# A change to a kernel

A Trainium2 kernel in raw Bass. Each change is traced through the code before it is run; then its result is given, and at the end why.

## The inputs

From the reference program:

~~~python
D_MODEL = 1024
BATCH = 1
SEQ = 512
DEPTH = 2
DEC_BATCH = 1
DEC_SEQ = 32
PAST_LEN = 256
CHUNK = 64
HEAD_DIM = 64
H_A = 8
H_B = 4
H_C = 16
D_A = H_A * HEAD_DIM
D_B = H_B * 2 * HEAD_DIM
D_C = H_C * HEAD_DIM
IN_AB = 3 * D_A + 3 * D_B
IN_C = 3 * D_C + H_C
A_LEFT_CHUNKS = 8
A_PAST = A_LEFT_CHUNKS * CHUNK
A_BAND = A_PAST + CHUNK
REL_CLIP = 128
D_FF = 2816
N_SUB = 3
MACARON_W = 0.5
Q_BLOCK = 128
EPS = 1e-6
NEG_INF = -1e30
FORGET_BIAS_INIT = 3.0
ATTN_SCALE = HEAD_DIM ** -0.5
kernel_name = 'hybrid_chunk_stream_encoder_step'
_drawn_inputs = setup_inputs
def setup_inputs(seed: int = 0) -> dict:
    key = jax.random.key(seed)
    ks = jax.random.split(key, 32)
    n_even = (DEPTH + 1) // 2
    n_odd = DEPTH // 2
    a_win = min(A_PAST, PAST_LEN)
    def nrm(k, shape, s):
        return jax.random.normal(k, shape, jnp.float32) * s
    return {
        'x_prompt': nrm(ks[0], (BATCH, SEQ, D_MODEL), 1.0),
        'x_sample': nrm(ks[1], (DEC_BATCH, DEC_SEQ, D_MODEL), 1.0),
        'c_prompt': nrm(ks[2], (BATCH, D_MODEL), 1.0),
        'c_sample': nrm(ks[3], (DEC_BATCH, D_MODEL), 1.0),
        'cache_a_k': nrm(ks[4], (n_even, DEC_BATCH, a_win, H_A, HEAD_DIM), 1.0),
        'cache_a_v': nrm(ks[5], (n_even, DEC_BATCH, a_win, H_A, HEAD_DIM), 1.0),
        'cache_b_k': nrm(ks[6], (n_even, DEC_BATCH, PAST_LEN, H_B, 2 * HEAD_DIM), 1.0),
        'cache_b_v': nrm(ks[7], (n_even, DEC_BATCH, PAST_LEN, H_B, 2 * HEAD_DIM), 1.0),
        'cache_c_k': nrm(ks[8], (n_odd, DEC_BATCH, PAST_LEN, H_C, HEAD_DIM), 1.0),
        'cache_c_v': nrm(ks[9], (n_odd, DEC_BATCH, PAST_LEN, H_C, HEAD_DIM), 1.0),
        'cache_c_logf': jax.nn.log_sigmoid(FORGET_BIAS_INIT + nrm(ks[10], (n_odd, DEC_BATCH, PAST_LEN, H_C), 1.0)),
        'w_ada': nrm(ks[11], (DEPTH, D_MODEL, 3 * N_SUB * D_MODEL), 0.1 * D_MODEL ** -0.5),
        'b_ada': nrm(ks[12], (DEPTH, 3 * N_SUB * D_MODEL), 0.02),
        'norm_pre': 1.0 + nrm(ks[13], (DEPTH, N_SUB, D_MODEL), 0.05),
        'norm_post': 1.0 + nrm(ks[14], (DEPTH, N_SUB, D_MODEL), 0.05),
        'ffn_w_gate': nrm(ks[15], (DEPTH, 2, D_MODEL, D_FF), D_MODEL ** -0.5),
        'ffn_w_up': nrm(ks[16], (DEPTH, 2, D_MODEL, D_FF), D_MODEL ** -0.5),
        'ffn_w_down': nrm(ks[17], (DEPTH, 2, D_FF, D_MODEL), D_FF ** -0.5),
        'w_in_ab': nrm(ks[18], (n_even, D_MODEL, IN_AB), D_MODEL ** -0.5),
        'w_out_ab': nrm(ks[19], (n_even, D_A + D_B, D_MODEL), (D_A + D_B) ** -0.5),
        'relpos_a': nrm(ks[20], (n_even, H_A, 2 * REL_CLIP + 1), 0.2),
        'lambda_b': nrm(ks[21], (n_even, 4, HEAD_DIM), 0.1),
        'subln_b': 1.0 + nrm(ks[22], (n_even, 2 * HEAD_DIM), 0.05),
        'w_in_c': nrm(ks[23], (n_odd, D_MODEL, IN_C), D_MODEL ** -0.5),
        'b_f': FORGET_BIAS_INIT + nrm(ks[24], (n_odd, H_C), 0.5),
        'w_out_c': nrm(ks[25], (n_odd, D_C, D_MODEL), D_C ** -0.5),
    }
def setup_inputs(seed=0):
    import zlib
    import numpy as np
    out = dict(_drawn_inputs(seed))
    spreads = {}
    factors = {'relpos_a': 2.927}
    for name, (base, spread) in spreads.items():
        noise = np.random.default_rng([zlib.crc32(name.encode()), seed]).standard_normal(out[name].shape)
        drawn = base * np.exp(spread * noise) if base else spread * noise
        out[name] = __import__('jax').numpy.asarray(drawn.astype(out[name].dtype))
    for name, factor in factors.items():
        out[name] = (out[name] * factor).astype(out[name].dtype)
    return out
~~~

## The kernel

This version passes the check below. Parts that the changes do not touch are left out, as marked.

~~~python
from contextlib import ExitStack
import numpy as np
import concourse.bass as bass
from concourse import mybir
F32 = mybir.dt.float32
F32R = mybir.dt.float32r
I32 = mybir.dt.int32
ALU = mybir.AluOpType
ACT = mybir.ActivationFunctionType
AX = mybir.AxisListType
P = 128
DM = 1024
KT = DM // P
SEQ, DEC, PAST = 512, 32, 256
TOK = SEQ + DEC
HALF = TOK // 2
NG = 4
GT = HALF // NG
QT = SEQ // P
D_FF = 2816
FT = D_FF // P
HD = 64
# ... lines 23 to 29 left out
KIND = ["ffn", "ab", "ffn", "ffn", "c", "ffn"]
# ... lines 31 to 40 left out
DCH = ((0, 8), (8, 7), (15, 7))
ONCE = {"ffn": 6, "ab": 2, "c": 2}
POOL_X = [(6, 7)] * 6
APART = {"ffn": (7,), "ab": (6, 7), "c": (6, 7)}
NORM_V = [(0, 1)] * 5 + [(0, 1, 2, 3)]
# ... lines 46 to 52 stand in the diff
           5: {4: 34, 8: 35}}
DN_JOBS = {0: {4 * i: 12 + i for i in range(4)}, 2: {5 * i: 22 + i for i in range(3)},
           3: {5 * i: 31 + i for i in range(3)}, 5: {}}
JOB_ORDER = list(START) + list(range(4, NJOB))
JOB_POS = {n: i for i, n in enumerate(JOB_ORDER)}
# ... lines 58 to 67 left out
class Plan:
    def __init__(self):
        self.units = {}
        self.order = []
# ... lines 72 to 79 left out
    def load(self, name, tiles, split=True, hl=None, behind=None):
        slot = len(self.order) % NRAW
# ... lines 82 to 85 left out
        if split:
            u["idx"] = self.splits
            self.splits += 1
            if hl is None:
# ... lines 90 to 177 left out
def program(nc, ins, outs):
# ... lines 179 to 196 left out
    rel_scratch = nc.dram_tensor("rel_scratch", (8, P, 384), F32, kind="Internal").ap()
    dec_scratch = nc.dram_tensor("decay_scratch", (16, SEQ + PAST + DEC), F32, kind="Internal").ap()
# ... lines 199 to 212 left out
    with ExitStack() as ctx:
        def sem(name):
            return ctx.enter_context(nc.semaphore(name))
        cursor = [((nc.sbuf_base + 63) // 64) * 64]
        def sb_at(name, shape, dt, offset):
            return nc.alloc_sbuf_tensor_at(name, shape, dt, offset=offset)
        def size(shape):
            return int(np.prod(shape[1:])) * 4
        def sb(name, shape, dt=F32):
            t = sb_at(name, shape, dt, cursor[0])
            cursor[0] += (size(shape) + 31) // 32 * 32
# ... lines 224 to 227 left out
        x = sb("x", [P, KT, TOK])
        h_at = cursor[0]
        h_hi = sb("h_hi", [P, KT, TOK], F32R)
        lo_at = cursor[0]
        h_lo = sb("h_lo", [P, KT, TOK], F32R)
        y = sb_at("y", [P, KT, TOK], F32, h_at)
        pre = sb_at("pre", [P, KT, TOK], F32, lo_at)
        work = sb("work", [P, 2, TOK])
        sums_at = cursor[0]
        sums = sb("sums", [P, 2, 3, HALF])
        xy = sb("xy", [P, TOK])
        mean_c = sb("mean_c", [P, 2, GT])
        acc_at = cursor[0]
        acc = sb("acc", [P, 2, JOB])
        rstd = sb_at("rstd", [P, 2, HALF], F32, acc_at)
        root = sb_at("root", [P, 2, 2, GT], F32, acc_at + size([1, 2, HALF]))
        q_c = sb_at("q_c", [P, 2, GT], F32, acc_at + size([1, 2, HALF]) + size([1, 2, 2, GT]))
        assert size([1, 2, HALF]) + size([1, 6, GT]) <= size([1, 2, JOB])
        ident = sb("ident", [P, P])
# ... lines 247 to 261 left out
        row_inv = sb("row_inv", [P, 10])
# ... lines 263 to 268 left out
        union = cursor[0]
        act_hi = sb("act_hi", [P, FT, TOK], F32R)
        act_lo = sb("act_lo", [P, FT, TOK], F32R)
        end = cursor[0]
# ... lines 273 to 275 left out
        def slots(kind, n, at, cols=P):
            for i in range(n):
                hl = sb_at(f"{kind}_slot{i}", [P, 2, KT, cols], F32R, at + i * size([1, 2, KT, cols]))
# ... lines 279 to 313 left out
        cursor[0] = union
# ... lines 315 to 317 left out
        kT = sb("kT", [P, 2, TOK])
# ... lines 319 to 323 left out
        ckT = sb("ckT", [P, 2, PAST])
# ... lines 325 to 334 left out
        cursor[0] = mixer_top
# ... lines 336 to 349 left out
        ps_s = ctx.enter_context(nc.psum_tensor("ps_s", [P, 2, 512], F32))
        ps_t = ctx.enter_context(nc.psum_tensor("ps_t", [P, 512], F32))
        ps_o = ctx.enter_context(nc.psum_tensor("ps_o", [P, 512], F32))
        def pair(a):
# ... lines 354 to 432 left out
        s_ps = sem("s_ps")
        s_added = sem("s_added")
        s_maxed = sem("s_maxed")
        exp_done = sem("exp_done")
        inv_done = sem("inv_done")
        comb_half = sem("comb_half")
        comb_done = sem("comb_done")
        pv_done = sem("pv_done")
        o_read = sem("o_read")
        ot_ps = sem("ot_ps")
        inv_out = sem("inv_out")
        o_hi_done = sem("o_hi_done")
        o_lo_done = sem("o_lo_done")
        b_sq_done = sem("b_sq_done")
        b_std = sem("b_std")
        b_inv = sem("b_inv")
        b_scaled = sem("b_scaled")
        rel_done = sem("rel_done")
        rel_dram = sem("rel_dram")
# ... lines 452 to 468 left out
        def mixer_counts(kind):
            c = [dict(s=0, tr=0, pv=0, ot=0, inv=0, comb=0) for _ in range(10)]
            for st in range(9):
                n = dict(c[st])
                k = who(kind, st - 1)
                if st >= 1:
                    n["s"] += 10
                    n["tr"] += 5 if k == "b" else 10
                    n["pv"] += 5
                    n["ot"] += 0 if k == "b" else 5
                    n["inv"] += 0 if k == "b" else 5
# ... lines 480 to 489 left out
        off["c"]["ot"] += 8
        class Stage:
            def __init__(self, kind, st):
                self.kind, self.st = kind, st
                self.j = 1 if kind == "ab" else 4
                self.att = who(kind, st - 1) if st >= 1 else None
                self.par = (st - 1) % 2 if st >= 1 else None
                self.new = st % 2 if st < 8 else None
# ... lines 498 to 500 left out
                self.order = [(t, hh) for t in (3, 2, 1, 0, QT) for hh in (0, 1)]
            def at(self, key):
                return off[self.kind][key] + counts[self.kind][self.st][key]
# ... lines 504 to 510 left out
        def stages(emit, kind, after_first=None):
            emit(Stage(kind, 0))
            if after_first is not None:
# ... lines 514 to 520 left out
        def split_next(half_split, st, s):
            if st.new is not None and s >= 0 and s % 4 < 2 and s < 10:
                u = st.unit(s // 4 + 1) if s < 8 else next_unit(st)
                if u is not None:
                    half_split(u, s % 4)
        def tr_plan(st):
            lag = 3 if st.att == "b" else 2
            found = []
            for s in range(STEPS + 2):
# ... lines 530 to 537 stand in the diff
        def by_vector(n):
            return n % 2 == 0
        def copies_to(n):
            return sum(by_vector(q) == by_vector(n) for q in range(n + 1))
        nat_order = [(a, t) for t in (0, 1) for a in (0, 1)] + [(a, t) for t in (2, 3, QT) for a in (0, 1)]
        def keys(t):
# ... lines 544 to 549 stand in the diff
            return ("d", j, m, 2) if KIND[j] == "ffn" else ("o", j, m)
        def out_total(j):
            return 2 * KT * (j + 1)
        def rstd_at(j, a, n):
            return 2 + 4 * j + 2 * a + n if j + 1 < NSUB else 2 + 4 * j + a + n
# ... lines 555 to 562 left out
        def adds(j, a, m):
            before = sum(2 * (KT - 1 - len(APART[k])) for k in KIND[:j])
            order = item_order(KIND[j])
            return before + sum(0 < q < APART[KIND[j]][0] for q, _ in order[:order.index((m, a)) + 1])
        def slot_before(j, a, m):
            order = item_order(KIND[j])
            return order[order.index((m, a)) - 2]
# ... lines 570 to 577 left out
        def columns(halves):
            return slice(halves[0] * HALF, (halves[-1] + 1) * HALF)
        def gate_out(i, up):
            f, halves = items_gu[i]
            return pair(int(up)) if len(halves) == 2 else bank(2 * int(up) + i % 2)
# ... lines 583 to 586 left out
        def _(sp):
            def slot_free(u):
                if u["prev"] is None:
# ... lines 590 to 595 left out
            def load(name, src, cols=P):
# ... lines 597 to 600 left out
                sp.dma_start(raw[:, u["slot"], 0:u["tiles"], 0:cols], src).then_inc(raw_in[u["slot"]], 16)
# ... lines 602 to 609 left out
            turn = [0]
            sp.dma_start(c_rows[0:8, :], c_prompt.rearrange("g (k p) -> (g k) p", p=P)).then_inc(const_in, 16)
            sp.dma_start(c_rows[8:16, :], c_sample.rearrange("g (k p) -> (g k) p", p=P)).then_inc(const_in, 16)
            for k, src in enumerate((norm_pre, norm_post)):
                sp.dma_start(norm_rows[48 * k:48 * k + 48, :],
                             src.rearrange("l s (k p) -> (l s k) p", p=P)).then_inc(const_in, 16)
# ... lines 616 to 627 left out
            for j, kind in enumerate(KIND):
                if kind == "ffn":
                    for f in range(FT):
# ... lines 631 to 635 left out
                        if j == 0 and f == 3:
                            sp.wait_ge(rel_dram, 32)
                            sp.dma_start(rel_scratch[:, :, :], rel_rows.rearrange("h (o n) -> h o n", o=1)
                                         .broadcast_to([8, P, 384])).then_inc(rel_spread, 16)
# ... lines 640 to 643 left out
                else:
                    if kind == "c":
                        load(("f", j), wfl_d, 16)
                    for st in range(8):
# ... lines 648 to 652 left out
                        if kind == "ab" and st == 0:
                            sp.wait_ge(rel_spread, 16)
                            sp.wait_ge(unit_done, ws.after(("d", 0, 7, 2)))
                            for hd in range(8):
                                src = bass.AP(rel_scratch.tensor, 384 * P * hd + P - 1, [[384 - 1, P], [1, 2 * P]])
                                sp.dma_start(rel_bias[:, hd, :], src).then_inc(rel_loaded, 16)
# ... lines 659 to 669 left out
            for par in range(2):
                sp.wait_ge(kv_stored[par], 64 * 8)
            sp.wait_ge(lf_stored, 32)
        @block.gpsimd
        def _(pool):
            nc.gpsimd.memset(silu_pad[:], 0.0).then_inc(silu_zero, 1)
            nc.gpsimd.memset(ident[:], 0.0).then_inc(pool_const, 1)
# ... lines 677 to 688 left out
            for g in range(2):
                pool.wait_ge(pool_const, 12 + g)
                nc.gpsimd.memset(sel[HD * g:HD * g + HD, g:g + 1], 1.0).then_inc(pool_const, 1)
            pool.wait_ge(pool_const, 14)
            pool.dma_start(lam_in[:].rearrange("p a d -> p (a d)"),
                           lambda_b[0].rearrange("(o a) d -> o (a d)", o=1).broadcast_to([P, 4 * HD])).then_inc(lam_landed, 16)
            pool.dma_start(sub_g[:], subln_b[0:1, :].broadcast_to([P, P])).then_inc(lam_landed, 16)
# ... lines 696 to 765 left out
            def kv(st):
                if st.st < 8:
                    n = who(st.kind, st.st)
                    pool.wait_ge(pv_done, st.at("pv"))
                    settle(pool)
                    pool.dma_start(ck_nat[:, st.new], cache_in[n][0][st.tile_of(0)]).then_inc(cache_k[st.new], 16)
                    pool.dma_start(cv_nat[:, st.new], cache_in[n][1][st.tile_of(0)]).then_inc(cache_v[st.new], 16)
                    if n == "c":
# ... lines 774 to 777 left out
                        for hh in range(2):
                            pool.dma_start(dk_b[:, st.new, hh, :],
                                           dec_rows[2 * st.tile_of(0) + hh].broadcast_to([P, SEQ + PAST + DEC])
                                           ).then_inc(dk_in[st.new], 16)
                    pool.wait_ge(tr_out, st.at("tr") + (counts[st.kind][st.st + 1]["tr"] - counts[st.kind][st.st]["tr"]))
                    settle(pool)
                    for src, (dp, ds) in zip((k_nat, v_nat), kv_out[n]):
                        pool.dma_start(dp[st.tile_of(0)], src[:, st.new, 0:QT, :]).then_inc(kv_stored[st.new], 16)
                        pool.dma_start(ds[st.tile_of(0)], src[0:DEC, st.new, QT, :]).then_inc(kv_stored[st.new], 16)
# ... lines 787 to 810 left out
        def _(pe):
# ... lines 812 to 979 left out
            def project(j, kind):
# ... lines 981 to 983 left out
                for part, group in enumerate(groups_of):
                    for i, (name, halves) in enumerate(group):
# ... lines 986 to 1000 left out
                        src = (act_hi, act_lo) if kind == "ffn" else (o_hi, o_lo)
# ... lines 1002 to 1016 left out
            nc.tensor.transpose(ps_s[:, 0, 16:112], norm_rows[:], ident[0:96, 0:96]).then_inc(const_tr, 1)
            nc.tensor.transpose(ps_s[:, 1, 0:72], ada_rows[:, 0, :], ident[0:72, 0:72])
            nc.tensor.transpose(ps_s[:, 1, 72:144], ada_rows[:, 1, :], ident[0:72, 0:72]).then_inc(const_tr, 1)
            pe.wait_ge(x_in, 32)
            for m in range(KT):
# ... lines 1022 to 1025 left out
                nc.tensor.transpose(lin[:, 2 * (m % 2) + 1, 0:DEC], x_nat[0:DEC, QT, m * P:(m + 1) * P],
                                    ident[0:DEC, 0:DEC]).then_inc(xt_ps, 1)
# ... lines 1028 to 1046 left out
            def stage(st):
                order = st.order
                att = st.att
# ... lines 1050 to 1068 left out
                def turn(i):
                    new, base = st.new, st.at("tr")
                    if st.st == 0 and i == 0:
                        pe.wait_ge(pre_done, 2 * KT * (st.j + 1))
                    if i == 0:
                        pe.wait_ge(kv_evac, evs + 1)
                        src = kT[:, new, :]
                    elif i == 1:
                        pe.wait_ge(kv_evac, evs + 2)
                        src = vT[:, :]
                    n = tr_plan(st).index((i, "turn"))
                    if turn_bank(st, i) is ps_t:
                        wait_tr(base + (1 if st.st == 0 and i == 2 else n))
                    if i < 2:
                        for t in range(QT):
                            m = nc.tensor.transpose(turn_bank(st, i)[:, t * P:(t + 1) * P], src[:, t * P:(t + 1) * P],
                                                    ident[:])
                    else:
                        pe.wait_ge(cache_k[new], 16 * (st.same_new + 1))
                        nc.tensor.transpose(ps_t[0:DEC, 0:P], kT[:, new, SEQ:TOK], ident[:])
                        nc.tensor.transpose(ps_t[0:DEC, P:2 * P], vT[:, SEQ:TOK], ident[:])
                        for c in range(2):
                            m = nc.tensor.transpose(ps_t[:, (2 + c) * P:(3 + c) * P], ck_nat[:, new, c, :], ident[:])
                    m.then_inc(tr_ps, 1)
                def wait_tr(n):
                    pe.wait_ge(tr_out, n)
                def scores(j):
                    t, hh = order[j]
                    par, r = st.par, rows(order[j][0])
                    hs = slice(HD * hh, HD * hh + HD)
                    q0 = t * P if t < QT else SEQ
                    if j == 0:
                        pe.wait_ge(kv_evac, evs)
# ... lines 1102 to 1118 stand in the diff
                    t = order[j][0]
                    slot = (j - 1 if att == "b" else j) % PSLOTS
                    if att == "b":
                        pe.wait_ge(comb_done, st.at("comb") + q + 1)
                    else:
                        pe.wait_ge(exp_done, st.at("s") + j + 1)
                    wait_tr(st.at("tr") + tr_plan(st).index((j + lag, "probs")))
                    if t == QT:
                        settle(pe)
                    if t < QT:
                        for b in range(t + 1):
                            m = nc.tensor.transpose(ps_t[:, b * P:(b + 1) * P], probs[:, slot, b * P:(b + 1) * P], ident[:])
                    else:
                        for b in range(2):
                            nc.tensor.transpose(ps_t[:, b * P:b * P + DEC], probs[0:DEC, slot, b * P:(b + 1) * P],
                                                ident[0:DEC, 0:DEC])
                        m = nc.tensor.transpose(ps_t[0:DEC, 2 * P:2 * P + DEC], probs[0:DEC, slot, PAST:PAST + DEC],
                                                ident[0:DEC, 0:DEC])
                    m.then_inc(tr_ps, 1)
                def values(j, q):
                    t, hh = order[j]
                    r, par = rows(t), st.par
                    pe.wait_ge(tr_out, st.at("tr") + tr_plan(st).index((j + lag, "probs")) + 1)
                    if q >= 1:
                        pe.wait_ge(o_read, st.at("pv") + q)
                    if t == QT:
                        pe.wait_ge(cache_v[par], 16 * (st.same_att + 1))
                    out = ps_o[0:r, (q % 2) * P:(q % 2) * P + P]
                    n = t + 1 if t < QT else 3
                    for b in range(n):
                        if t < QT:
                            lhs, rhs = probsT[:, q % 2, b, :], v_nat[:, par, b, :]
                        elif b < 2:
                            lhs, rhs = probsT[:, q % 2, b, 0:DEC], cv_nat[:, par, b, :]
                        else:
# ... lines 1154 to 1164 stand in the diff
                    blocks = t + 1 if t < QT else 3
                    for b in range(blocks):
                        for hh in (0, 1):
                            hs = slice(HD * hh, HD * hh + HD)
                            if t < QT:
                                lhs, rhs = v_nat[:, par, b, hs], probsT[:, hh, b, :]
                            elif b < 2:
                                lhs, rhs = cv_nat[:, par, b, hs], probsT[:, hh, b, 0:DEC]
                            else:
# ... lines 1174 to 1186 stand in the diff
                        pe.wait_ge(kv_evac, evs)
                    else:
                        pe.wait_ge(o_lo_done, 20 + 2 * hd)
                    for t in range(QT):
                        m = nc.tensor.transpose(out[:, t * P:(t + 1) * P], b_nat[:, hd, t, :], ident[:])
                    m.then_inc(ot_ps, 1)
                    nc.tensor.transpose(out_dec, b_nat[0:DEC, hd, QT, :], ident[0:DEC, 0:DEC]).then_inc(ot_ps, 1)
                if st.st == 0:
                    head(st.j, st.kind)
                    if st.kind == "c":
                        pe.wait_ge(var_done, 2 * st.j + 2)
                        pe.wait_ge(fl_in, 32)
                        for t in range(2):
                            m = nc.tensor.transpose(ps_s[0:16, 0, t * P:(t + 1) * P], clf_nat[:, t, :], ident[:])
                        m.then_inc(fl_ps, 1)
                    for i in range(3):
                        turn(i)
                    return
                for s in range(STEPS + 2):
                    if st.new is not None and s < LIN_STEPS:
                        lin_chunk(s, 0)
                        lin_chunk(s, 1)
                    if st.st == 8:
                        for m, k in OUT_PART[st.kind].get(s, ()):
                            if k == 0:
                                pe.wait_ge(kv_evac, evs)
                            if k == OUT_LAST[st.kind]:
                                pe.wait_ge(o_lo_done, st.at("ot"))
                            if k > OUT_LAST[st.kind]:
                                pe.wait_ge(o_lo_done, st.at("ot") + 2 * (k - OUT_LAST[st.kind]))
                            out_part(st.j, m, k)
                    j = s - lag
                    if 0 <= j < 10 and (att != "b" or j % 2):
                        transpose_probs(j, j // 2 if att == "b" else j)
                    j = s - lag - 1
# ... lines 1222 to 1233 stand in the diff
                        turn_normed(3, ps_s[:, 0, :], ps_s[:, 1, 0:DEC])
            for j, kind in enumerate(KIND):
                if kind == "ffn":
                    if j == 0:
# ... lines 1238 to 1241 left out
                else:
                    def turn_forget():
                        pe.wait_ge(fl_done, FL_DECAY)
                        for t in range(QT + 1):
                            m = nc.tensor.transpose(ps_s[0:rows(t), 0, 16 * t:16 * t + 16],
                                                    logf[:, t * P:t * P + rows(t)], ident[0:16, 0:16])
                        m.then_inc(fl_ps, 1)
                        for t in range(QT + 1):
                            t0 = t * P if t < QT else SEQ + PAST
                            m = nc.tensor.transpose(ps_s[0:rows(t), 1, 16 * t:16 * t + 16],
                                                    decay[:, t0:t0 + rows(t)], ident[0:16, 0:16])
# ... lines 1253 to 1255 left out
                    pe.wait_ge(o_lo_done, off["c"]["ot"] if kind == "ab" else off["c"]["ot"] + 40)
# ... lines 1257 to 1260 left out
            for n, (a, t) in enumerate(nat_order):
# ... lines 1262 to 1269 left out
                for k in range(4):
                    m = nc.tensor.transpose(lin[0:rows(t), n % 4, k * P:(k + 1) * P],
                                            x[:, 4 * a + k, t * P:t * P + rows(t)], ident[:])
                m.then_inc(nat_ps, 1)
        @block.scalar
        def _(act):
# ... lines 1276 to 1292 left out
            def take(j, m, a):
# ... lines 1294 to 1296 left out
                src = bank(2 * (m % 2) + a)
# ... lines 1298 to 1471 left out
            def project_mixer(j, kind):
                act.wait_ge(s_ps, off["c"]["s"] * (1 if kind == "ab" else 2))
                act.wait_ge(pv_done, off["c"]["pv"] + (40 if kind == "c" else 0))
                for par in range(2):
                    act.wait_ge(kv_stored[par], 256 * (1 + (kind == "c")))
# ... lines 1477 to 1495 left out
            nc.scalar.activation(silu_c[:].rearrange("p k g -> p g k"),
                                 ps_s[:, 0, 0:16].rearrange("p (g k) -> p g k", g=2), ACT.Silu).then_inc(silu_c_done, 1)
# ... lines 1498 to 1500 left out
            nc.scalar.activation(silu_first[:, 0:2], ps_s[:, 0, 0:16:KT], ACT.Silu).then_inc(silu_c_done, 1)
# ... lines 1502 to 1539 left out
            def stage(st):
                order, att = st.order, st.att
                plan_t = tr_plan(st)
                def evac(k, a=None):
                    halves = (0, 1) if a is None else (a,)
                    act.wait_ge(unit_done, ws.count[("q", st.j, st.st, k), halves[-1]])
                    dst = (kT[:, st.new, :], vT[:], qT[:, st.new, :])[k]
                    src = pair((0, 1, 0)[k]) if a is None else bank((0, 2, 3)[k])
                    nc.scalar.activation(two(dst) if a is None else dst[:, half(a)], src, ACT.Copy,
                                         scale=HD ** -0.5 if k == 2 else 1.0).then_inc(kv_evac, 1)
                def empty_turn(i):
                    n = plan_t.index((i, "turn"))
                    act.wait_ge(tr_ps, st.at("tr") + n + 1)
                    if i < 2:
                        if i == 0:
                            act.wait_ge(kv_stored[st.new], 64 * st.same_new)
                        dst = (v_nat if i else k_nat)[:, st.new, 0:QT, :].rearrange("p t n -> p (t n)")
                        nc.scalar.activation(dst, turn_bank(st, i)[:, :], ACT.Copy).then_inc(tr_out, 1)
                    else:
                        nc.scalar.activation(k_nat[0:DEC, st.new, QT, :], ps_t[0:DEC, 0:P], ACT.Copy)
                        nc.scalar.activation(v_nat[0:DEC, st.new, QT, :], ps_t[0:DEC, P:2 * P], ACT.Copy)
                        nc.scalar.activation(ckT[:, st.new, :], ps_t[:, 2 * P:4 * P], ACT.Copy).then_inc(tr_out, 1)
                def empty_probs(j, q, lag):
                    t = order[j][0]
                    act.wait_ge(tr_ps, st.at("tr") + plan_t.index((j + lag, "probs")) + 1)
                    if q >= 2:
                        act.wait_ge(pv_done, st.at("pv") + (q - 1 if att == "b" else q // 2))
# ... lines 1567 to 1575 left out
                def exps(j):
                    t = order[j][0]
                    r, n = rows(t), keys(t)
                    act.wait_ge(s_maxed, st.at("s") + j + 1)
                    nc.scalar.activation(probs[0:r, j % PSLOTS, 0:n], probs[0:r, j % PSLOTS, 0:n], ACT.Exp,
                                         bias=neg_max[0:r, j:j + 1], accum_out=row_sum[0:r, j:j + 1])\
                        .then_inc(exp_done, 1)
                def inv_copy(q):
                    r = rows(order[2 * q][0])
                    act.wait_ge(ot_ps, st.at("ot") + q + 1)
                    nc.scalar.activation(inv_t[:, q % 2, 0:r], ps_o[:, (2 + q % 2) * P:(2 + q % 2) * P + r], ACT.Copy)\
                        .then_inc(inv_out, 1)
                def out_hi(q):
                    t = order[2 * q][0]
                    r = rows(t)
                    act.wait_ge(o_read, st.at("pv") + q + 1)
                    nc.scalar.activation(o_hi[:, st.tile_of(-1), t * P:t * P + r], o_nat[:, q % 2, 0:r], ACT.Copy)\
                        .then_inc(o_hi_done, 1)
                def b_square(q):
                    t = order[2 * q][0]
                    r = rows(t)
                    act.wait_ge(o_read, st.at("pv") + q + 1)
# ... lines 1598 to 1600 left out
                if st.st == 0:
                    first_stage(st, evac, empty_turn)
                    return
                lag = 3 if att == "b" else 2
                if st.kind == "ab" and st.st == 7:
                    b_root(0, 3)
                for s in range(STEPS + 2):
                    if att == "b" and st.st == 8 and s in (0, 2, 4):
                        normed_hi(s // 2, lin[:, 2, :], lin[:, 3, 0:DEC])
# ... lines 1610 to 1618 stand in the diff
                    if st.st == 8 and s == 11:
                        act.wait_ge(s_ps, st.at("s") + 10)
                        split(("o", st.j, 3))
                    j = s - lag - 2
                    if att != "b" and 0 <= j < 10 and j % 2:
                        out_hi(j // 2)
                    j = s - lag - 1
                    if att != "b" and 0 <= j < 10 and j % 2:
                        inv_copy(j // 2)
                    j = s - lag
                    if 0 <= j < 10 and (att != "b" or j % 2):
                        empty_probs(j, j // 2 if att == "b" else j, lag)
# ... lines 1631 to 1638 stand in the diff
            def b_root(h0, h1):
                act.wait_ge(b_sq_done, 5 * h1)
                act.wait_ge(b_inv, 1)
                heads = b_sq[:, h0:h1, :].rearrange("p h t -> p (h t)")
                nc.scalar.activation(heads, heads, ACT.Sqrt, scale=1.0 / P, bias=eps[:, 0:1]).then_inc(b_std, 1)
            def normed_hi(hd, src, src_dec):
                act.wait_ge(ot_ps, 20 + 2 * hd + 1)
                nc.scalar.activation(o_hi[:, 4 + hd, 0:SEQ], src, ACT.Copy).then_inc(o_hi_done, 1)
                act.wait_ge(ot_ps, 20 + 2 * hd + 2)
                nc.scalar.activation(o_hi[:, 4 + hd, SEQ:TOK], src_dec, ACT.Copy).then_inc(o_hi_done, 1)
            def empty_forget():
                for n, (dst, k) in enumerate(((lf_nat, 0), (dqT, 1))):
                    act.wait_ge(fl_ps, 2 + n)
                    nc.scalar.activation(dst[:, 0:QT, :], ps_s[:, k, 0:64].rearrange("p (t h) -> p t h", h=16),
                                         ACT.Copy).then_inc(fl_act, 1)
                    nc.scalar.activation(dst[0:DEC, QT, :], ps_s[0:DEC, k, 64:80], ACT.Copy).then_inc(fl_act, 1)
            for j, kind in enumerate(KIND):
# ... lines 1656 to 1658 left out
                else:
                    stages(stage, kind, empty_forget if kind == "c" else None)
                    if kind == "ab":
                        b_root(3, 4)
                        normed_hi(3, ps_s[:, 0, :], ps_s[:, 1, 0:DEC])
                    project_mixer(j, kind)
            for n, (a, t) in enumerate(nat_order):
                if not by_vector(n):
                    act.wait_ge(nat_ps, n + 1)
                    nc.scalar.activation(x_nat[0:rows(t), t, a * 512:a * 512 + 512], lin[0:rows(t), n % 4, :], ACT.Copy)\
                        .then_inc(nat_a, 1)
        @block.vector
        def _(dve):
# ... lines 1672 to 1678 left out
            def half_split(u, part):
# ... lines 1680 to 1684 left out
                t = slice(4 * part, 4 * part + 4)
# ... lines 1686 to 1712 left out
            def fold(nth):
                dve.wait_ge(acc_step, 16 * nth + 16)
                step(nc.vector.tensor_tensor(acc[0:HD, 0, :], acc[0:HD, 0, :], acc[HD:P, 0, :], ALU.add))
                nc.vector.tensor_tensor(acc[HD:P, 0, :], acc[0:HD, 1, :], acc[HD:P, 1, :], ALU.add).then_inc(acc_folded, 1)
            def coefs(n):
                j, kind, tiles = coef_of(n)
                par = j % 2
# ... lines 1720 to 1724 left out
                src = job_cols(n).rearrange("p (k g) -> p k g", g=2)
                if kind == 0:
                    nc.vector.tensor_tensor(co_shift[:, par, tiles, :], src, bias, ALU.add).then_inc(job_coef, 1)
# ... lines 1728 to 1992 left out
            nc.vector.tensor_copy(norms[:].rearrange("p a s k -> p (a s k)"), ps_s[:, 0, 16:112]).then_inc(vec_const, 1)
            dve.wait_ge(const_tr, 2)
            nc.vector.tensor_copy(ada_b[:].rearrange("p l f -> p (l f)"), ps_s[:, 1, 0:144]).then_inc(vec_const, 1)
# ... lines 1996 to 1999 left out
            for m in range(KT + 1):
                if m < KT:
                    dve.wait_ge(xt_ps, m + 1)
                    nc.vector.tensor_copy(x[:, m, 0:SEQ], lin[:, 2 * (m % 2), :])
                    nc.vector.tensor_copy(x[:, m, SEQ:TOK], lin[:, 2 * (m % 2) + 1, 0:DEC]).then_inc(x_copied, 1)
# ... lines 2005 to 2024 left out
            nc.vector.tensor_copy(rel_rev[:, 0:P - 1], rel_in[:, 2 * REL:2 * REL + 1].broadcast_to([8, P - 1]))\
# ... lines 2026 to 2044 left out
            def first_stage(st):
# ... lines 2046 to 2048 left out
                else:
# ... lines 2050 to 2053 left out
                    step(nc.vector.memset(rel_bias[0:HD, :, 2 * P - HD:2 * P], NEG))
                    step(nc.vector.tensor_copy(dist[:], dist_i[:]))
                    step(nc.vector.scalar_tensor_tensor(dist[:], dist[:], -1.0, dist[:], ALU.mult, ALU.max))
                    step(nc.vector.memset(dist[0:HD, SEQ - HD:SEQ], 1e35))
                    nc.vector.memset(b_sq[:], 1.0).then_inc(b_inv, 1)
                    dve.wait_ge(b_inv, 1)
                split(("q", j, 1, 0))
            def stage(st):
                order, att = st.order, st.att
                lag = 3 if att == "b" else 2
                def add_bias(j):
# ... lines 2065 to 2071 stand in the diff
                        dve.wait_ge(tr_ps, st.at("tr") + tr_plan(st).index((at, "probs")) + 1)
                    if att == "a":
                        hd = 2 * st.tile_of(-1) + hh
                        near = 2 * P if 0 < t < QT else P if t == 0 else P + DEC
                        if n > near:
                            nc.vector.tensor_scalar(dst[:, 0:n - near], src[:, 0:n - near], rel_bias[0:r, hd, 0:1],
                                                    None, ALU.add)
                        lo = 0 if t else P
                        i = nc.vector.tensor_tensor(dst[:, n - near:n], src[:, n - near:n],
                                                    rel_bias[0:r, hd, lo:lo + near], ALU.add)
                    elif att == "b":
                        d0 = SEQ - P - (t * P if t < QT else PAST)
                        i = nc.vector.scalar_tensor_tensor(dst[:, 0:n], dist[0:r, d0:d0 + n],
                                                           neg_slope[0:r, bass.ds(st.tile_of(-1), 1)],
                                                           src[:, 0:n], ALU.mult, ALU.add)
                    else:
                        hd = 2 * st.tile_of(-1) + hh
                        k0 = 0 if t < QT else SEQ
                        if j == 0:
                            dve.wait_ge(dk_in[st.par], 32 * (st.same_att - 3))
                        i = nc.vector.scalar_tensor_tensor(dst[:, 0:n], src[:, 0:n], dqT[0:r, t, bass.ds(hd, 1)],
                                                           dk_b[0:r, st.par, hh, k0:k0 + n], ALU.add, ALU.subtract)
                    i.then_inc(s_added, 1)
                    dve.wait_ge(s_added, st.at("s") + j + 1)
                    if att == "c":
                        nc.vector.tensor_tensor(dst[:, n - r:n], dst[:, n - r:n], causal[0:r, 0:r], ALU.add)\
                            .then_inc(masked, 1)
                        dve.wait_ge(masked, st.at("s") - off["c"]["s"] + j + 1)
                    nc.vector.tensor_reduce(neg_max[0:r, j:j + 1], dst[:, 0:n], AX.X, ALU.max, negate=True)\
                        .then_inc(s_maxed, 1)
                def invert(j):
                    r = rows(order[j][0])
                    dve.wait_ge(exp_done, st.at("s") + j + 1)
                    nc.vector.reciprocal(row_inv[0:r, j:j + 1], row_sum[0:r, j:j + 1]).then_inc(inv_done, 1)
                def combine(q):
                    t = order[2 * q][0]
                    r, n = rows(t), keys(t)
                    a, b = (2 * q) % PSLOTS, (2 * q + 1) % PSLOTS
                    dve.wait_ge(inv_done, st.at("s") + 2 * q + 2)
                    nc.vector.tensor_scalar(probs[0:r, b, 0:n], probs[0:r, b, 0:n], row_inv[0:r, 2 * q + 1:2 * q + 2],
                                            lam[0:r, 7:8], ALU.mult, ALU.mult).then_inc(comb_half, 1)
                    dve.wait_ge(comb_half, st.at("comb") + q + 1)
                    nc.vector.scalar_tensor_tensor(probs[0:r, a, 0:n], probs[0:r, a, 0:n], row_inv[0:r, 2 * q:2 * q + 1],
                                                   probs[0:r, b, 0:n], ALU.mult, ALU.add).then_inc(comb_done, 1)
                def take(q):
                    t = order[2 * q][0]
                    r = rows(t)
                    if att == "b":
                        dve.wait_ge(pv_done, st.at("pv") + q + 1)
                        nc.vector.tensor_copy(b_nat[0:r, st.tile_of(-1), t, :], ps_o[0:r, (q % 2) * P:(q % 2) * P + P])\
                            .then_inc(o_read, 1)
                        return
                    dve.wait_ge(inv_out, st.at("inv") + q + 1)
                    nc.vector.tensor_tensor(o_nat[:, q % 2, 0:r], ps_o[:, (q % 2) * P:(q % 2) * P + r],
                                            inv_t[:, q % 2, 0:r], ALU.mult).then_inc(o_read, 1)
                def out_lo(q):
                    t = order[2 * q][0]
                    r = rows(t)
                    dve.wait_ge(o_hi_done, st.at("ot") + q + 1)
                    c = slice(t * P, t * P + r)
# ... lines 2132 to 2136 left out
                lag = 3 if att == "b" else 2
                for s in range(STEPS + 2):
# ... lines 2139 to 2141 left out
                    if 0 <= j < 10:
                        invert(j)
                        if att == "b" and j % 2:
                            combine(j // 2)
                    j = s - lag - 2
                    if att != "b" and 0 <= j < 10 and j % 2:
# ... lines 2148 to 2174 left out
            def normed_lo(hd, src, src_dec):
                dve.wait_ge(o_hi_done, 20 + 2 * hd + 1)
                nc.vector.tensor_tensor(o_lo[:, 4 + hd, 0:SEQ], src, o_hi[:, 4 + hd, 0:SEQ].bitcast(F32),
                                        ALU.subtract).then_inc(o_lo_done, 1)
                dve.wait_ge(o_hi_done, 20 + 2 * hd + 2)
# ... lines 2180 to 2243 left out
def kernel(**inputs):
# ... lines 2245 to 2248 left out
    for name in _INS:
        a = np.ascontiguousarray(inputs[name])
        arrays[f"in_{name}"] = a
        ins.append(nc.dram_tensor(f"in_{name}", a.shape, mybir.dt.from_np(a.dtype), kind="ExternalInput").ap())
# ... lines 2253 to 2256 left out
~~~

## The check

Each version is built for the chip and then run in the instruction-level simulator with its race detector on. The run must end, and the outputs must be finite and agree with the reference within bounds. A version can fail by a data race, a semaphore race, a deadlock, NaN or inf, wrong values, a read of memory that it has not written, or a refusal by the build. The simulator fills memory that was never written with NaN and refuses most reads of bytes that still belong to an earlier tile. The race detector takes semaphore waits and drains, with what follows from them, as order. Queue order serves between TensorE's matmuls and transposes, except in the row-tile case below; on another engine it does not order a compute instruction's write after an earlier compute instruction's read, whatever the distance. It also counts as data races, when nothing orders them, two engines on one PSUM bank and 32-partition quadrant, reads included; two matmuls from different row tiles of one tiling mode into one bank and quadrant; and two Pool instructions in which different Q7 cores both read or both write the same 16 partitions, the cores being counted from each operand's start partition. A wait on an engine's compute instruction covers its earlier compute instructions. Most reads of SBUF or PSUM bytes last written under another tensor's name are refused, padding included.

## Change 1, to the kernel above

~~~diff
--- before.py
+++ after.py
@@ -46,7 +46,8 @@
 FL_DECAY = 15
 STEPS = 14
 LIN_STEPS = 12
-TURN_STEPS = (4, 8, 11)
+SCORE_STEPS = {0: 2, 2: 2, 4: 4, 8: 2}
+TURN_STEPS = {"a": (4, 8, 11), "c": (4, 8, 11), "b": (5, 9, 11), None: (4, 8, 11)}
 GU_JOBS = {0: {f: 4 + i for i, f in enumerate((4, 6, 8, 10, 12, 14, 16, 18))},
            2: {f: 16 + i for i, f in enumerate((4, 7, 10, 13, 16, 19))},
            3: {f: 25 + i for i, f in enumerate((4, 7, 10, 13, 16, 19))},
@@ -530,8 +531,8 @@
                 j = s - lag
                 if st.att is not None and 0 <= j < 10 and (st.att != "b" or j % 2):
                     found.append((s, "probs"))
-                if st.new is not None and s in TURN_STEPS:
-                    found.append((TURN_STEPS.index(s), "turn"))
+                if st.new is not None and s in TURN_STEPS[st.att]:
+                    found.append((TURN_STEPS[st.att].index(s), "turn"))
             return found
         def turn_bank(st, i):
             return ps_o if st.st == 0 and i == 1 else ps_t
@@ -544,6 +545,9 @@
             return (t + 1) * P if t < QT else PAST + DEC
         def rows(t):
             return P if t < QT else DEC
+        def score_bank(j, t):
+            at = keys(1) if t == 0 else 0
+            return ps_s[0:rows(t), j % 2, at:at + keys(t)]
         def last_before(j, m, a):
             return 2 * KT * j + item_order(KIND[j]).index((m, a))
         def item_unit(j, m):
@@ -1102,17 +1106,18 @@
                         pe.wait_ge(tr_out, st.at("tr"))
                         pe.wait_ge(rstd_done, 2 * st.j)
                         pe.wait_ge(y_norm_v, y_norms(st.j, 0, -1)[1])
-                    if j >= 2:
+                    if j >= 2 and t != 0:
                         pe.wait_ge(s_added, st.at("s") + j - 1)
                     lhs = qT[hs, par, q0:q0 + r]
                     if t == QT:
                         settle(pe)
                     if t < QT:
-                        m = nc.tensor.matmul(ps_s[0:r, j % 2, 0:keys(t)], lhs, kT[hs, par, 0:keys(t)],
+                        m = nc.tensor.matmul(score_bank(j, t), lhs, kT[hs, par, 0:keys(t)],
                                              start=True, stop=True)
                     else:
-                        nc.tensor.matmul(ps_s[0:r, j % 2, 0:PAST], lhs, ckT[hs, par, :], start=True, stop=True)
-                        m = nc.tensor.matmul(ps_s[0:r, j % 2, PAST:PAST + DEC], lhs, kT[hs, par, SEQ:TOK],
+                        out = score_bank(j, t)
+                        nc.tensor.matmul(out[:, 0:PAST], lhs, ckT[hs, par, :], start=True, stop=True)
+                        m = nc.tensor.matmul(out[:, PAST:PAST + DEC], lhs, kT[hs, par, SEQ:TOK],
                                              start=True, stop=True)
                     m.then_inc(s_ps, 1)
                 def transpose_probs(j, q):
@@ -1154,11 +1159,18 @@
                             lhs, rhs = probsT[0:DEC, q % 2, b, 0:DEC], v_nat[0:DEC, par, QT, :]
                         m = nc.tensor.matmul(out, lhs, rhs, start=b == 0, stop=b == n - 1)
                     m.then_inc(pv_done, 1)
+                def turn_inverse(n):
+                    t = order[2 * n][0]
+                    r = rows(t)
+                    pe.wait_ge(inv_done, st.at("s") + 2 * n + 2)
+                    pe.wait_ge(o_read, st.at("pv") + n)
+                    wide = row_inv[0:r, 2 * n:2 * n + 2].rearrange("p (h o) -> p h o", o=1).broadcast_to([r, 2, HD])
+                    nc.tensor.transpose(ps_o[:, (2 + n % 2) * P:(2 + n % 2) * P + r], wide, ident[0:r, 0:r])\
+                        .then_inc(ot_ps, 1)
                 def pair_values(n):
                     t = order[2 * n][0]
                     r, par = rows(t), st.par
                     pe.wait_ge(tr_out, st.at("tr") + tr_plan(st).index((2 * n + 1 + lag, "probs")) + 1)
-                    pe.wait_ge(o_read, st.at("pv") + n)
                     if t == QT:
                         pe.wait_ge(cache_v[par], 16 * (st.same_att + 1))
                     c = slice((n % 2) * P, (n % 2) * P + r)
@@ -1174,13 +1186,6 @@
                                 lhs, rhs = v_nat[0:DEC, par, QT, hs], probsT[0:DEC, hh, b, 0:DEC]
                             m = nc.tensor.matmul(ps_o[hs, c], lhs, rhs, start=b == 0, stop=b == blocks - 1)
                     m.then_inc(pv_done, 1)
-                    pe.wait_ge(inv_done, st.at("s") + 2 * n + 2)
-                    c = slice((2 + n % 2) * P, (2 + n % 2) * P + r)
-                    for hh in (0, 1):
-                        m = nc.tensor.matmul(ps_o[HD * hh:HD * hh + HD, c],
-                                             row_inv[0:r, 2 * n + hh:2 * n + hh + 1].broadcast_to([r, HD]),
-                                             ident[0:r, 0:r], start=True, stop=True)
-                    m.then_inc(ot_ps, 1)
                 def turn_normed(hd, out, out_dec):
                     pe.wait_ge(b_scaled, hd + 1)
                     if hd == 0:
@@ -1222,12 +1227,13 @@
                     if att == "b" and 0 <= j < 10 and j % 2:
                         values(j, j // 2)
                     if att != "b" and 0 <= j < 10 and j % 2:
+                        turn_inverse(j // 2)
                         pair_values(j // 2)
-                    if s < 10 and s % 2 == 0:
-                        scores(s)
-                        scores(s + 1)
-                    if st.new is not None and s in TURN_STEPS:
-                        turn(TURN_STEPS.index(s))
+                    if s in SCORE_STEPS:
+                        for i in range(SCORE_STEPS[s]):
+                            scores(s + i)
+                    if st.new is not None and s in TURN_STEPS[att]:
+                        turn(TURN_STEPS[att].index(s))
                     if att == "b" and st.st == 8 and s in (0, 2, 4):
                         turn_normed(s // 2, lin[:, 2, :], lin[:, 3, 0:DEC])
                     if att == "b" and st.st == 8 and s == STEPS + 1:
@@ -1610,9 +1616,11 @@
                     if att == "b" and st.st == 8 and s == 13:
                         nc.scalar.activation(b_warm[:, 0:1], eps[:, 0:1], ACT.Sqrt)
                     if st.new is not None:
+                        if s == 12 and att == "b":
+                            empty_turn(2)
                         if s in (4, 8, 12):
                             evac(s // 4 - 1)
-                        if s == 12:
+                        if s == 12 and att != "b":
                             empty_turn(2)
                     if st.st == 8 and s in (3, 6):
                         split(("o", st.j, s // 3))
@@ -1631,8 +1639,8 @@
                     j = s - lag - 2
                     if 0 <= j < 10 and j % 2 and att == "b":
                         b_square(j // 2)
-                    if st.new is not None and s in TURN_STEPS[0:2]:
-                        empty_turn(TURN_STEPS.index(s))
+                    if st.new is not None and s in TURN_STEPS[att][0:2]:
+                        empty_turn(TURN_STEPS[att].index(s))
                     if s < 10:
                         exps(s)
                     split_next(half_split, st, s)
@@ -2065,7 +2073,7 @@
                     t, hh = order[j]
                     r, n = rows(t), keys(t)
                     dst = probs[0:r, j % PSLOTS, :]
-                    src = ps_s[0:r, j % 2, :]
+                    src = score_bank(j, t)
                     dve.wait_ge(s_ps, st.at("s") + j + 1)
                     if j >= PSLOTS and (att != "b" or j % 2 == 0):
                         at = j - PSLOTS + lag + (att == "b")
~~~

### Trace

1. The hunks, in order.
 - Constants: `SCORE_STEPS` is added, and `TURN_STEPS` becomes a table keyed by attention kind.
 - `tr_plan`: turn positions are taken per kind, which sets `tr_ps`/`tr_out` indices.
 - `score_bank(j, t)`: a view of `ps_s`; t = 0 is moved to columns 256:384.
 - `scores`: the `s_added` wait is skipped for t = 0, and the outputs use `score_bank`.
 - `turn_inverse`: new, a transpose of broadcast `row_inv` into `ps_o`, incrementing `ot_ps`.
 - `pair_values`: loses its `o_read` wait and its trailing `row_inv` matmuls with their `inv_done` wait.
 - PE loop: `turn_inverse` now precedes `pair_values`; scores are issued 2, 2, 4, 2 at steps 0, 2, 4, 8.
 - ACT loop: `empty_turn(2)` comes before `evac(2)` for kind b; turn steps are per kind.
 - DVE `add_bias`: `src` becomes `score_bank(j, t)`.

2. Score indices. `order` runs t = 3, 2, 1, 0, QT with two heads each: j = 0,1 have t = 3; 2,3 t = 2; 4,5 t = 1; 6,7 t = 0; 8,9 QT. Step 0 issues 0,1; step 2 issues 2,3; step 4 issues 4,5,6,7; step 8 issues 8,9. All ten are issued, in order, so `s_ps` still rises one per score. At t = 1, `keys` is 256, so score 4 writes bank 0 columns 0:256 and score 6 writes bank 0 columns 256:384. The bytes are disjoint and stay inside the 512 floats of one bank. The source of `add_bias` matches, and its slices `0:n` with n = 128 fit the view.

3. Is progress preserved? In step 4, `scores(4)` waits for `s_added` base+3 and `scores(5)` for base+4. Adds 2 and 3 need only scores 2 and 3, issued in step 2. In step 8, `scores(8)` waits for base+7 and `scores(9)` for base+8, supplied by adds of scores issued in step 4. The left-out `PSLOTS` can gate those adds on `tr_ps`; its value is not visible, so no more is claimed there. No cycle appears from the printed score waits.

4. Is the missing wait of scores 6 and 7 harmless because the columns differ? `ps_s` is `[P, 2, 512]` F32, 2 KiB per index, so `j % 2` selects one whole bank. `add_bias(4)` waits for `s_ps` base+5 and then VectorE reads bank 0 columns 0:256 on 128 partitions. `scores(6)` writes bank 0 on the same 128 partitions. Its last `s_added` wait is the one inherited from `scores(5)`, base+4, meaning adds 0 to 3 are done. Add 4 raises the count to base+5, which nothing before `scores(6)` requires. The read of add 4 waits only for base+5 of `s_ps`, whereas score 6 gives base+7. Neither access is ordered after the other. The Trainium skill's PSUM page states that collisions go by bank and quadrant, disjoint columns included. In stage 8 of kind c, bank 1 has the same situation with add 5 and `scores(7)`. Add 4 against score 6 is unordered in every attending stage.

5. Could another PE wait in step 4 cover add 4? Besides the `lin_chunk` or `out_part` calls, whose `lo_done` and `kv_evac` waits do not cover add 4, the items before the scores are `transpose_probs` of j ≤ 2 and the value work of pair 0. They wait on exponentials or combinations of earlier scores and on `inv_done` base+2. Step 4 issues the four scores consecutively, with no wait between `scores(5)` and `scores(6)`. The `tr_ps` wait inside `add_bias`, where it applies, delays add 4 behind earlier PE transposes, never behind score 6. The question of step 4 stays open as a fault.

6. `turn_inverse(n)` legality: `row_inv[0:r, 2n:2n+2]` broadcasts to r × 2 × 64, giving a 128 × r output: rows 0:64 hold head 0's inverse and rows 64:128 head 1's, the same layout as the removed matmuls. At n = 4, r = 32 and `ident[0:32, 0:32]` matches. `inv_done` base+2n+2 covers both columns. Its `o_read` wait for pv+n precedes `pair_values(n)` in the queue, so the removed wait is retained for both.

7. What did the old position of the `ot_ps` increment carry? Formerly `ot_ps` came after the value matmuls, so a wait on it covered them. `inv_copy(q)` waits only for `ot_ps` ot+q+1, and `take(q)` for kinds a and c waits only for `inv_out` inv+q+1. Trip n = 0: PE issues `turn_inverse(0)` with the increment, then `pair_values(0)`. ScalarE may read `ps_o` columns 256:384 while TensorE writes columns 0:128 of that same bank. `inv_out` then releases `take(0)`, which reads columns 0:128 with no `pv_done` wait.

8. Does something else put `pair_values(0)` before `take(0)`? `pair_values(0)` waits on `tr_out`, which only delays it. PE program order gives `ot_ps` no coverage of later instructions. On VectorE, `take` of kind b waits on `pv_done`, but the a/c branch prints no such wait. Lines 2139 to 2153 around the calls are partly left out, but `take` itself is printed whole and unchanged, so the direct read-after-write has no visible order at trips n = 1, 3 and 4; at n = 0 `add_bias(4)` comes first and waits for score 4, issued behind `pair_values(0)`. A middle trip n = 1 has it with columns 128:256, and the last trip n = 4 with 32 columns. A read before the matmul would give stale or unwritten values on an unlucky schedule.

9. Turns for kind b: lag is 3, probability transposes occur at 4, 6, 8, 10, 12 and turns at 5, 9, 11. ACT empties in the order 4, 5, 6, 8, 9, 10, then turn 2 at the start of step 12, then the transposes of step 12. That agrees with `tr_plan`. `evac(0)` at ACT step 4 and `evac(1)` at step 8 precede turns 0 and 1. For a and c the old steps remain; at step 12 the existing order is unchanged. This part closes.

10. Weighing: the counts and layouts balance, and no printed wait forms a cycle. Two sets of PSUM accesses are left unordered: VectorE reading score 4 against TensorE writing score 6 in the same bank (in stage 8 of kind c also 5 against 7), and `ps_o` read by ScalarE and VectorE while `pair_values` writes it. The first attending stage already contains both. The forecast is a data race reported by the detector, ahead of any value mismatch.

Verdict before the run: it fails with a data race (chance of passing: 3 in 100).

### Result

The version was refused by the build.

~~~text
AssertionError: matmul: the stationary operand (lhsT) lowers to [[10, 128], [1, 2], [0, 64]], which must be a [K, M] pattern with exactly one free dimension (got 3 dims including the partition dim); slice or rearrange lhsT so its free dims merge (the compiler back end: "RHS AP can only have one free dimension")
  line 1261, in _: stages(stage, kind, turn_forget if kind == "c" else None)
  line 517, in stages: emit(Stage(kind, st))
  line 1230, in stage: turn_inverse(j // 2)
  line 1168, in turn_inverse: nc.tensor.transpose(ps_o[:, (2 + n % 2) * P:(2 + n % 2) * P + r], wide, ident[0:r, 0:r])\
~~~

## Why change 1 failed

Another version passed the same check. Against the failing version (the hunks that bear on the fault; one other is left out):

~~~diff
--- before.py
+++ after.py
@@ -233,7 +233,9 @@
         h_lo = sb("h_lo", [P, KT, TOK], F32R)
         y = sb_at("y", [P, KT, TOK], F32, h_at)
         pre = sb_at("pre", [P, KT, TOK], F32, lo_at)
+        work_at = cursor[0]
         work = sb("work", [P, 2, TOK])
+        inv_wide = sb_at("inv_wide", [P, 2, P], F32, work_at)
         sums_at = cursor[0]
         sums = sb("sums", [P, 2, 3, HALF])
         xy = sb("xy", [P, TOK])
@@ -442,6 +444,7 @@
         o_read = sem("o_read")
         ot_ps = sem("ot_ps")
         inv_out = sem("inv_out")
+        inv_spread = sem("inv_spread")
         o_hi_done = sem("o_hi_done")
         o_lo_done = sem("o_lo_done")
         b_sq_done = sem("b_sq_done")
@@ -1162,11 +1165,10 @@
                 def turn_inverse(n):
                     t = order[2 * n][0]
                     r = rows(t)
-                    pe.wait_ge(inv_done, st.at("s") + 2 * n + 2)
+                    pe.wait_ge(inv_spread, st.at("inv") + n + 1)
                     pe.wait_ge(o_read, st.at("pv") + n)
-                    wide = row_inv[0:r, 2 * n:2 * n + 2].rearrange("p (h o) -> p h o", o=1).broadcast_to([r, 2, HD])
-                    nc.tensor.transpose(ps_o[:, (2 + n % 2) * P:(2 + n % 2) * P + r], wide, ident[0:r, 0:r])\
-                        .then_inc(ot_ps, 1)
+                    nc.tensor.transpose(ps_o[:, (2 + n % 2) * P:(2 + n % 2) * P + r], inv_wide[0:r, n % 2, :],
+                                        ident[0:r, 0:r])
                 def pair_values(n):
                     t = order[2 * n][0]
                     r, par = rows(t), st.par
@@ -1588,7 +1590,7 @@
                         .then_inc(exp_done, 1)
                 def inv_copy(q):
                     r = rows(order[2 * q][0])
-                    act.wait_ge(ot_ps, st.at("ot") + q + 1)
+                    act.wait_ge(pv_done, st.at("pv") + q + 1)
                     nc.scalar.activation(inv_t[:, q % 2, 0:r], ps_o[:, (2 + q % 2) * P:(2 + q % 2) * P + r], ACT.Copy)\
                         .then_inc(inv_out, 1)
                 def out_hi(q):
@@ -2074,7 +2076,7 @@
                     r, n = rows(t), keys(t)
                     dst = probs[0:r, j % PSLOTS, :]
                     src = score_bank(j, t)
-                    dve.wait_ge(s_ps, st.at("s") + j + 1)
+                    dve.wait_ge(s_ps, st.at("s") + (j + 3 if t == 1 else j + 1))
                     if j >= PSLOTS and (att != "b" or j % 2 == 0):
                         at = j - PSLOTS + lag + (att == "b")
                         dve.wait_ge(tr_ps, st.at("tr") + tr_plan(st).index((at, "probs")) + 1)
@@ -2111,6 +2113,13 @@
                     r = rows(order[j][0])
                     dve.wait_ge(exp_done, st.at("s") + j + 1)
                     nc.vector.reciprocal(row_inv[0:r, j:j + 1], row_sum[0:r, j:j + 1]).then_inc(inv_done, 1)
+                    if att == "b" or j % 2 == 0:
+                        return
+                    n = j // 2
+                    dve.wait_ge(inv_done, st.at("s") + j + 1)
+                    pair = row_inv[0:r, j - 1:j + 1].rearrange("p (h o) -> p h o", o=1)
+                    nc.vector.tensor_copy(inv_wide[0:r, n % 2, :].rearrange("p (h d) -> p h d", h=2),
+                                          pair.broadcast_to([r, 2, HD])).then_inc(inv_spread, 1)
                 def combine(q):
                     t = order[2 * q][0]
                     r, n = rows(t), keys(t)
~~~

The build refuses the stationary operand of the transpose in `turn_inverse`. `row_inv` is `[P, 10]`, so `row_inv[0:r, 2 * n:2 * n + 2]` steps 10 per partition and 1 between two columns. The `rearrange` and `broadcast_to([r, 2, HD])` then add a step of 0 with count 64. At r = 128 that is the message's `[[10, 128], [1, 2], [0, 64]]`. The two free dimensions cannot merge: a merged pair needs an outer step equal to inner step times count, 0 × 64 = 0, and here it is 1. The TensorE page says a transpose computes `in.T @ identity` and a matmul `lhsT.T @ rhs`, so the data, `wide`, is lhsT. The limit of one free dimension comes from the message. The removed matmuls each broadcast one column to `[r, HD]`, a single free dimension of step 0.

The passing version cures it. After the reciprocals, `nc.vector.tensor_copy` writes the two broadcast halves into `inv_wide`. The transpose then reads `inv_wide[0:r, n % 2, :]`, 128 contiguous elements, after waiting on `inv_spread`. The three-dimensional broadcast stays only on a VectorE read, which the passing build accepts.

On a chip. The build refuses this version, so no program exists and nothing reaches a chip.

The trace in hindsight. Step 6 went wrong. It headed itself "legality" yet, apart from the two waits, which it read correctly, it checked only the output's size and layout and that `ident[0:32, 0:32]` matches at n = 4. It assumed that a `[r, 2, HD]` broadcast view serves as TensorE's stationary operand. Writing the steps out from `row_inv = sb("row_inv", [P, 10])` would have shown two unmergeable free dimensions, where the removed code kept to one column per matmul. Step 10 therefore ranked races first, although a refusal by the build precedes any run.

The two races it named were not run in this version, but the printed waits support both as likely. For steps 4 and 5, the passing version makes the adds of t = 1 wait for `j + 3` on `s_ps`: add 4 waits for base+7, so score 6 is done. For steps 7 and 8, its `inv_copy` waits on `pv_done` at `q + 1`, which covers the inverse transpose and the value matmuls, and `take` follows through `inv_out`. It has neither fault.

To carry over. When a change feeds a new broadcast or rearranged view to a TensorE transpose or matmul as its stationary operand, write out its step and count pairs and check that the free dimensions merge into one, before tracing any ordering.
